# A change to a kernel

A Trainium2 kernel in Tile. Each change is traced through the code before it is run; then its result is given, and at the end why.

## The inputs

From the reference program:

~~~python
D_MODEL = 1024
BATCH = 1
SEQ = 512
DEPTH = 2
HEAD_DIM = 64
N_Q_HEADS = 8
N_KV_HEADS = 2
GQA_GROUP = N_Q_HEADS // N_KV_HEADS
WINDOW = 128
ROPE_THETA = 10000.0
RET_HEADS = 4
RET_QK_DIM = 128
RET_V_DIM = 2 * RET_QK_DIM
RET_CHUNK = 128
RET_THETA = 10000.0
D_FF = 4 * D_MODEL
EPS = 1e-6
ATT_Q = N_Q_HEADS * HEAD_DIM
ATT_KV = N_KV_HEADS * HEAD_DIM
RET_QK = RET_HEADS * RET_QK_DIM
RET_V = RET_HEADS * RET_V_DIM
SPLIT_SIZES = (ATT_Q, ATT_KV, ATT_KV, RET_QK, RET_QK, RET_V, RET_V, D_MODEL, D_MODEL)
W_IN = sum(SPLIT_SIZES)
SPLIT_POINTS = tuple(int(v) for v in np.cumsum(SPLIT_SIZES)[:-1])
GRID_W = 64
CTX_LEN = 256
D_MIX = D_MODEL
D_MLSTM = D_MIX // 2
D_NA = D_MIX - D_MLSTM
H_MLSTM = D_MLSTM // HEAD_DIM
H_NA = D_NA // HEAD_DIM
N_GATE = 4 * H_MLSTM
D_IN = 4 * D_MLSTM + 3 * D_NA + N_GATE
MLSTM_CHUNK = 64
NA_ROWS_MAX = 8
NA_COLS = 16
D_FF_2 = 4 * D_MODEL
N_MOD = 6
ROPE_BASE = 10000.0
F_BIAS_LO = 3.0
F_BIAS_HI = 6.0
_drawn_inputs = setup_inputs
def setup_inputs(seed=0):
    out = dict(first_inputs(seed))
    for name, value in second_inputs(seed + 1).items():
        if name != "x":
            out[name + "_2"] = value
    return out
def setup_inputs(seed=0):
    import zlib
    import numpy as np
    out = dict(_drawn_inputs(seed))
    spreads = {}
    factors = {'sinks': 6.938,
     'norm1_g_2': 5.777,
     'mlstm_norm_g_2': 8.0,
     'rpb_2': 8.0,
     'norm2_g_2': 4.381,
     'final_g_2': 2.844}
    for name, (base, spread) in spreads.items():
        noise = np.random.default_rng([zlib.crc32(name.encode()), seed]).standard_normal(out[name].shape)
        drawn = base * np.exp(spread * noise) if base else spread * noise
        out[name] = jnp.asarray(drawn.astype(out[name].dtype))
    for name, factor in factors.items():
        out[name] = (out[name] * factor).astype(out[name].dtype)
    return out
~~~

## The kernel

This version passes the check below. Parts that the changes do not touch are left out, as marked.

~~~python
import itertools
import numpy as np
import concourse.bass as bass
from concourse import mybir
F32 = mybir.dt.float32
F32R = mybir.dt.float32r
AF = mybir.ActivationFunctionType
ALU = mybir.AluOpType
AX = mybir.AxisListType
PSUM = bass.MemoryType.PSUM
NEG = -1.0e30
EPS = 1e-6
T = 512
D = 1024
KT = 8
NU = 53
FF = 4096
Z_IN = 6912
def host_constants():
    c = {}
    c["c_id"] = np.eye(128, dtype=np.float32)
    pos = np.arange(T, dtype=np.float64)
# ... lines 23 to 30 left out
    ret = np.stack([np.cos(ang), np.sin(ang) * sgn[:, None]], 1)
    c["c_rot"] = np.concatenate([rope, ret], 1).astype(np.float32)
    q = np.arange(128)[:, None]
    k = np.arange(256)[None]
    rel = q + 128 - k
    c["c_band"] = np.where((rel >= 0) & (rel < 128), 0.0, NEG).astype(np.float32)
    lg = np.log(1.0 - 2.0 ** (-5.0 - np.arange(4)))
    j = np.arange(128)[:, None]
    i = np.arange(T)[None]
    d = np.where(i >= j, np.exp(lg[:, None, None] * np.maximum(i - j, 0)[None]), 0.0)
    c["c_dec"] = np.ascontiguousarray((d * 128.0 ** -0.5).transpose(1, 0, 2)).astype(np.float32)
    tok = np.arange(T)
    invf = 10000.0 ** (-np.arange(16) / 16.0)
    ang = np.concatenate([invf[:, None] * (tok // 64)[None], invf[:, None] * (tok % 64)[None]], 0)
    ang = ang[p % 32]
    sgn = np.where((p % 64) < 32, -1.0, 1.0)
    c["c_axial"] = np.stack([np.cos(ang), np.sin(ang) * sgn[:, None]], 1).astype(np.float32)
    s = np.arange(128)[:, None]
    t = np.arange(128)[None]
    c["c_tri"] = np.stack([np.where(t >= s, 0.0, NEG), np.where(t <= s, 0.0, NEG)], 1).astype(np.float32)
    rst = np.ones((64, T))
    rst[:32, 0::128] = 0.0
    rst[32:, 127::128] = 0.0
    c["c_rst"] = rst.astype(np.float32)
    sel = np.zeros((64, 8, 128))
    for pr in range(4):
        for d in range(2):
            for m in range(128):
                sel[32 * d + 2 * pr + m // 64, 2 * pr + d, m] = 1.0
    c["c_sel"] = sel.astype(np.float32)
    qc = (np.arange(128) % 16)[:, None]
    def win(lo, kc):
        return np.where((kc >= lo) & (kc <= lo + 15), 0.0, NEG)
    def patch(c0, w):
        return np.tile(np.arange(c0, c0 + w), 8)[None]
    first = np.maximum(qc, 8)
    last = np.minimum(qc, 8)
    c["c_win"] = np.concatenate([win(first, patch(16, 16)), win(first, patch(8, 8)),
                                 win(qc, patch(0, 16)), win(qc, patch(16, 16)),
                                 win(last, patch(0, 16)), win(last, patch(16, 8))], 1).astype(np.float32)
    return c
def lay_out(a):
    r = np.pad(np.asarray(a), ((0, 0), (0, 0), (0, 0), (8, 8)))
    return np.ascontiguousarray(r[:, :, ::-1, ::-1])
def woven(main, nmain, side, nside):
    j = 0
    for i, _ in enumerate(main):
        while side is not None and j * nmain < (i + 1) * nside:
            j += 1
            if next(side, StopIteration) is StopIteration:
                side = None
        yield
    if side is not None:
        yield from side
def weave(main, nmain, side, nside):
    run(woven(main, nmain, side, nside))
def run(*gens):
    for g in gens:
        for _ in g:
            pass
def staged(n, *stages):
    for i in range(n + len(stages) - 1):
        for d in reversed(range(len(stages))):
            if 0 <= i - d < n:
                stages[d](i - d)
        yield
def chain(*gens):
    for g in gens:
        yield from g
class Net:
    def __init__(self, tc, A, out):
        self.tc = tc
        self.nc = tc.nc
        self.A = A
        self.out = out
        self.n = 0
        self.marks = None
    def mark(self, label):
        if self.marks is not None:
            self.marks.append((self.nc.next_id(), label))
    def nm(self, base):
        self.n += 1
        return f"{base}_{self.n}"
    def pool(self, name, bufs=1, space=None):
        if space is None:
            return self.tc.tile_pool(name=name, bufs=bufs)
        return self.tc.tile_pool(name=name, bufs=bufs, space=space)
    def t(self, pool, shape, dt=F32, tag=None, bufs=None):
        tag = tag or self.nm("t")
        kw = {} if bufs is None else {"bufs": bufs}
        return pool.tile(shape, dt, name=self.nm(tag), tag=tag, **kw)
    def u(self, n=T, dt=F32):
        return self.t(self.up, [128, T], dt, "u")[:, :n]
    def ps(self, tag):
        return self.t(self.pp[tag], [128, 512], F32, tag)
    def packed(self, n):
        while True:
            if n == T:
                yield self.u()
            else:
                two = self.u()
                yield two[:, 0:n]
                yield two[:, n : 2 * n]
    def pair(self, n):
        if n == T:
            return self.u(T, F32R), self.u(T, F32R)
        t = self.u(T, F32R)
        return t[:, 0:n], t[:, n : 2 * n]
    def split(self, src, n=T, into=None):
        nc = self.nc
        hi, lo = into or self.pair(n)
        nc.scalar.activation(hi, src, AF.Copy)
        nc.vector.tensor_tensor(lo, src, hi.bitcast(F32), op=ALU.subtract)
        return hi, lo
    def scaled_split(self, src, g):
        nc = self.nc
        hi, lo = self.pair(T)
        nc.scalar.activation(hi, src, AF.Copy, scale=g)
        nc.vector.scalar_tensor_tensor(lo, src, g, hi.bitcast(F32), op0=ALU.mult, op1=ALU.subtract)
        return hi, lo
    def w_load(self, ap, kt, cols):
        st = self.t(self.wp, [128, 2048], F32, "wst", 2)
        v = st[:, : kt * cols].rearrange("p (k c) -> p k c", k=kt)
        self.nc.sync.dma_start(out=v, in_=ap.rearrange("(k p) c -> p k c", p=128))
        return v
    def w_split(self, v, kt, cols):
        nc = self.nc
        hi = self.t(self.wp, [128, 1024], F32R, "whi", 3)
        lo = self.t(self.wp, [128, 1024], F32R, "wlo", 3)
        h = hi[:, : kt * cols].rearrange("p (k c) -> p k c", k=kt)
        l = lo[:, : kt * cols].rearrange("p (k c) -> p k c", k=kt)
        nc.scalar.activation(h, v, AF.Copy)
        nc.vector.tensor_tensor(l, v, h.bitcast(F32), op=ALU.subtract)
        return h, l
    def w_tiles(self, ap, kt):
        C = ap.shape[1]
        per = 2048 // (kt * 128)
        for c0 in range(0, C, per * 128):
            n = min(per * 128, C - c0)
            v = self.w_load(ap[:, c0 : c0 + n], kt, n)
            for j in range(0, n, 128):
                yield self.w_split(v[:, :, j : j + 128], kt, 128)
    def mm3(self, ps, wh, wl, xh, xl, first, last):
        mm = self.nc.tensor.matmul
        mm(out=ps, lhsT=wh, rhs=xh, start=first, stop=False)
        mm(out=ps, lhsT=wh, rhs=xl, start=False, stop=False)
        mm(out=ps, lhsT=wl, rhs=xh, start=False, stop=last)
    def gemm_t(self, w, xs, n, kt, order=None):
        wh, wl = w
        ps = self.ps("g")[:, :n]
        order = list(order or range(kt))
        for k in order:
            self.mm3(ps, wh[:, k], wl[:, k], xs[k][0], xs[k][1], k == order[0], k == order[-1])
        return ps
    def products(self, ap, xs, n, kt, sink, order=None):
        for i, w in enumerate(self.w_tiles(ap, kt)):
            sink(i, self.gemm_t(w, xs, n, kt, order))
            yield
    def tok_products(self, ap, xs, nb, evac):
        cols = ap.shape[1]
        kper = 1024 // cols
# ... lines 192 to 195 left out
        mm = self.nc.tensor.matmul
        for b in range(nb):
# ... lines 198 to 206 left out
            yield
    def sq_acc(self, acc, src, first, n=T):
        nc = self.nc
        if first:
            nc.scalar.activation(acc, src, AF.Square)
        else:
            s = self.u(n)
            nc.scalar.activation(s, src, AF.Square)
            nc.vector.tensor_tensor(acc, acc, s, op=ALU.add)
    def rstd_cols(self, col, v, n):
        nc = self.nc
        sh = list(col.shape)
        m, s, y = [self.t(self.sp, [128, 16], F32, f"rs{i}", 2)[:, : sh[1]] for i in range(3)]
        nc.vector.tensor_scalar(m, v, 1.0 / n, EPS, op0=ALU.mult, op1=ALU.add)
        nc.scalar.activation(s, m, AF.Sqrt)
        nc.vector.reciprocal(s, s)
        nc.vector.tensor_tensor(y, s, s, op=ALU.mult)
        nc.vector.tensor_tensor(y, y, m, op=ALU.mult)
        nc.vector.tensor_scalar(y, y, -0.5, 1.5, op0=ALU.mult, op1=ALU.add)
        nc.vector.tensor_tensor(col, s, y, op=ALU.mult)
    def tok_sums(self, ps, accs, nb):
        mm = self.nc.tensor.matmul
        for b in range(nb):
            for i, a in enumerate(accs):
                mm(out=ps[:, b : b + 1], lhsT=a[:, b * 128 : (b + 1) * 128], rhs=self.ones[:, 0:1],
                   start=i == 0, stop=i == len(accs) - 1)
    def bcast(self, ps, col, nb):
        for b in range(nb):
            self.nc.tensor.matmul(out=ps[:, b * 128 : (b + 1) * 128],
                                  lhsT=col[:, b : b + 1].broadcast_to([128, 128]),
                                  rhs=self.ident, start=True, stop=True)
    def rms_end(self, acc, square=False, n=T):
        nc = self.nc
        nb = n // 128
# ... lines 241 to 250 left out
        row = self.u(n)
        nc.vector.tensor_copy(row, pb[:, :n])
        return col, row
    def transposes(self, srcs, n):
        for k in range(KT):
            ps = self.ps("g")
            for b in range(n // 128):
                self.nc.tensor.transpose(ps[:, b * 128 : (b + 1) * 128],
                                         srcs[b][k // 4][:, (k % 4) * 128 : (k % 4 + 1) * 128], self.ident)
            yield k, ps[:, :n]
    def load_tokens(self, ap, n):
        srcs = []
        for b in range(n // 128):
            srcs.append([self.u(), self.u()])
            for c in range(2):
                self.nc.sync.dma_start(out=srcs[b][c], in_=ap[b * 128 : (b + 1) * 128, c * T : (c + 1) * T])
        return srcs
    def get_x(self, d, n=T):
        src = self.packed(n)
        xs = []
        for k in range(KT):
            xs.append(next(src))
            self.nc.sync.dma_start(out=xs[k], in_=d[k])
        return xs
    def put_x(self, xs, d):
        for k in range(KT):
            self.nc.sync.dma_start(out=d[k], in_=xs[k])
    def swap_dma(self, dst, src, kind):
        dma = self.nc.sync.dma_start
        if kind == 0:
            for b in range(4):
                dma(out=dst[32 * b : 32 * b + 32], in_=src[32 * (b ^ 1) : 32 * (b ^ 1) + 32])
        else:
            dma(out=dst[0:128:2], in_=src[1:128:2])
            dma(out=dst[1:128:2], in_=src[0:128:2])
    def rotate(self, ps, cos, sin, kind):
        nc = self.nc
        z, zs = self.u(), self.u()
        nc.scalar.activation(z, ps, AF.Copy)
        self.swap_dma(zs, z, kind)
        nc.vector.tensor_tensor(z, z, cos, op=ALU.mult)
        nc.gpsimd.tensor_tensor(zs, zs, sin, op=ALU.mult)
        nc.vector.tensor_tensor(z, z, zs, op=ALU.add)
        return z
    def key_pairs(self, z, p0, n):
        nc = self.nc
        h2, l2 = self.pair(n)
        src = z[p0 : p0 + 64]
        nc.scalar.activation(h2[0:64], src, AF.Copy)
        nc.scalar.activation(h2[64:128], src, AF.Copy)
        same = h2[p0 : p0 + 64].bitcast(F32)
        nc.vector.tensor_tensor(l2[0:64], src, same, op=ALU.subtract)
        nc.vector.tensor_tensor(l2[64:128], src, same, op=ALU.subtract)
        return h2, l2
    def query_stack(self, z, p0, n, perm=None):
        nc = self.nc
        qs = self.u(n, F32R)
        o = 64 - p0
        src = z[p0 : p0 + 64]
        a, b = qs[p0 : p0 + 64], qs[o : o + 64]
        if perm is not None:
            src, a, b = perm(src, False), perm(a, True), perm(b, True)
        nc.scalar.activation(a, src, AF.Copy)
        nc.vector.tensor_tensor(b, src, a.bitcast(F32), op=ALU.subtract)
        return qs
    def consts(self):
        nc, A = self.nc, self.A
        cp = self.cp
        self.ident = self.t(cp, [128, 128])
        nc.sync.dma_start(out=self.ident, in_=A["c_id"])
        self.ones = self.t(cp, [128, 1])
        nc.gpsimd.memset(self.ones, 1.0)
    def attention(self, zq, zk, av, sink8, ao):
        nc = self.nc
        V = nc.vector
        mm = nc.tensor.matmul
        keys, qs, pairs, units = {}, {}, {}, {}
        def prep(p):
            if p % 2 == 0:
                keys[p // 2] = self.key_pairs(zk, 64 * (p // 2), T)
            qs[p] = [self.query_stack(zq[p], 64 * j, T) for j in range(2)]
        def scores(i):
            p, b = divmod(i, 4)
            if i == 0:
                prep(0)
            if b == 0:
                pairs[p] = [self.t(self.bp, [128, 4, 2], F32, tag, 3) for tag in ("mx", "den")]
            if b == 2 and p < 3:
                prep(p + 1)
            kh, kl = keys[p // 2]
            nb = 1 if b == 0 else 2
            nk = 128 * nb
            k0 = (b + 1 - nb) * 128
            S = self.ps("s").rearrange("p (j k) -> p j k", j=2)
            mx, den = pairs[p][:2]
            ss = self.u().rearrange("p (j k) -> p j k", j=2)
            nm = self.t(self.bp, [128, 2], F32, "nm", 3)
            for j in range(2):
                lq = qs[p][j][:, b * 128 : (b + 1) * 128]
                mm(out=S[:, j, :nk], lhsT=lq, rhs=kh[:, k0 : k0 + nk], start=True, stop=False)
                mm(out=S[:, j, :nk], lhsT=lq, rhs=kl[:, k0 : k0 + nk], start=False, stop=True)
            for j in range(2):
                V.tensor_tensor_reduce(ss[:, j, :nk], S[:, j, :nk], self.band[:, 256 - nk :], 1.0,
                                       sink8[:, 2 * p + j : 2 * p + j + 1], ALU.add, ALU.max, mx[:, b, j : j + 1])
            V.tensor_scalar(nm, mx[:, b], -0.125, None, op0=ALU.mult)
            for j in range(2):
                nc.scalar.activation(ss[:, j, :nk], ss[:, j, :nk], AF.Exp, bias=nm[:, j : j + 1], scale=0.125,
                                     accum_out=den[:, b, j : j + 1])
            units[i] = (nb, k0, ss)
        def turn(i):
            nb, k0, ss = units[i]
            pt = self.ps("t")
            for c in range(nb):
                for j in range(2):
                    nc.tensor.transpose(pt[:, (2 * c + j) * 128 : (2 * c + j + 1) * 128],
                                        ss[:, j, c * 128 : (c + 1) * 128], self.ident)
            P = self.u()
            if i % 2 == 0:
                nc.scalar.activation(P[:, : 256 * nb], pt[:, : 256 * nb], AF.Copy)
            else:
                V.tensor_copy(P[:, : 256 * nb], pt[:, : 256 * nb])
            units[i] = (nb, k0, P)
        def values(i):
            p, b = divmod(i, 4)
            nb, k0, P = units[i]
            if b == 0:
                pairs[p].append(self.na_pair())
            po = pairs[p][2]
            g = 64 * (p // 2)
            for j in range(2):
                for c in range(nb):
                    mm(out=po[:, b, j], lhsT=P[:, (2 * c + j) * 128 : (2 * c + j + 1) * 128],
                       rhs=av[:, k0 // 128 + c, g : g + 64], start=c == 0, stop=c == nb - 1)
            if b == 3:
                mx, den, _ = pairs[p]
                V.tensor_tensor(mx, sink8[:, 2 * p : 2 * p + 2].unsqueeze(1).broadcast_to([128, 4, 2]), mx, op=ALU.subtract)
                nc.scalar.activation(mx, mx, AF.Exp, scale=0.125)
                V.tensor_tensor(den, den, mx, op=ALU.add)
                pairs[p] = self.na_norm(po, den, 4)
        def finish(i):
            if i % 4 == 3:
                self.na_finish(pairs[i // 4], 4, None, ao)
# ... lines 393 to 431 left out
    def silu_gate(self, ps, row):
        nc = self.nc
        z, s = self.u(), self.u()
        nc.vector.tensor_tensor(z, ps, row, op=ALU.mult)
        nc.scalar.activation(s, z, AF.Sigmoid)
        nc.gpsimd.tensor_tensor(z, z, s, op=ALU.mult)
        return z
    def sig_gate(self, ps, row):
        nc = self.nc
        z = self.u()
        nc.vector.tensor_tensor(z, ps, row, op=ALU.mult)
        nc.scalar.activation(z, z, AF.Sigmoid)
        return z
    def mlp(self, w1, w2, xs, n, done, parts=4):
        nc = self.nc
        F = FF // parts
        for q in range(parts):
            us = []
            def up(i, ps):
                r = self.u(n)
                nc.scalar.activation(r, ps, AF.Relu)
                nc.vector.tensor_tensor(r, r, ps, op=ALU.mult)
                us.append(self.split(r, n))
            yield from self.products(w1[:, q * F : (q + 1) * F], xs, n, KT, up)
            yield from self.products(w2[q * F : (q + 1) * F, :], us, n, F // 128, lambda m, ps: done(q, m, ps))
# ... lines 457 to 487 left out
    def final_norm(self, xs, acc, hx):
        _, row = self.rms_end(acc)
        yield
        acc = self.u()
        for k in range(KT):
            self.nc.vector.scalar_tensor_tensor(xs[k], xs[k], self.gm[:, 4, k : k + 1], row, op0=ALU.mult, op1=ALU.mult)
            self.sq_acc(acc, xs[k], k == 0)
            yield
        yield from self.modulate(xs, acc, self.mods[0], 0, 0, T, hx)
        self.put_x(xs, self.xd)
# ... lines 498 to 501 left out
        col, row = self.rms_end(acc)
# ... lines 503 to 513 left out
        def projections():
            for h in range(4):
                for o in (768, 1280):
                    yield from self.products(
                        w_in[:, o + 128 * h : o + 128 * h + 128], hs, T, KT,
                        lambda i, ps: qk.append(self.split(self.rotate(ps, rot[:, 2], rot[:, 3], 1))))
                v = self.t(self.bp, [128, 4, 256], F32, "rv", 4)
                vs.append(v)
                yield from self.tok_products(
                    w_in[:, 1792 + 256 * h : 2048 + 256 * h], hs, 4,
                    lambda b, ps: nc.scalar.activation(v[:, b], ps, AF.Copy, scale=col[:, b : b + 1]))
# ... lines 525 to 529 left out
        def ret_gates(h):
            return self.products(w_in[:, 2816 + 256 * h : 3072 + 256 * h], hs, T, KT,
                                 lambda i, ps: gates.append(self.silu_gate(ps, row)))
        def mix_gates(m):
            for o in (3840, 4864):
                yield from self.products(w_in[:, o + 128 * m : o + 128 * m + 256], hs, T, KT,
                                         lambda i, ps: sg.append(self.sig_gate(ps, row)))
        def ret(h):
            return self.retention(h, qk[2 * h], qk[2 * h + 1], vs[h], lambda: gates[2 * h : 2 * h + 2], rt)
# ... lines 539 to 543 left out
        mx = []
# ... lines 545 to 565 left out
        hs = []
        def add_mix(m, ps):
            nc.vector.tensor_tensor(xs[m], xs[m], ps, op=ALU.add)
            hs.append(self.scaled_split(xs[m], gm[:, 2 + l, m : m + 1]))
            self.sq_acc(acc, xs[m], m == 0)
        run(self.products(A["w_out"][l], mx, T, KT, add_mix))
        _, r2 = self.rms_end(acc, square=True)
# ... lines 573 to 575 left out
        def done(q, m, ps):
            t = self.u()
            nc.vector.tensor_tensor(t, ps, r2, op=ALU.mult)
            nc.vector.tensor_tensor(xs[m], xs[m], t, op=ALU.add)
            if q == 3:
                if l == 0:
                    nxt.append(self.scaled_split(xs[m], gm[:, 1, m : m + 1]))
                self.sq_acc(acc2, xs[m], m == 0)
# ... lines 584 to 590 left out
    def store_x(self, xs, dst):
        nc = self.nc
        for b in range(4):
            for c in range(2):
                o = self.u()
                ps = self.ps("g")
                for k in range(4):
                    nc.tensor.transpose(ps[:, k * 128 : (k + 1) * 128], xs[4 * c + k][:, b * 128 : (b + 1) * 128], self.ident)
                nc.vector.tensor_copy(o, ps)
                nc.sync.dma_start(out=dst[b * 128 : (b + 1) * 128, c * T : (c + 1) * T], in_=o)
    def vec_cols(self):
        nc, A = self.nc, self.A
        self.vc = self.t(self.cp, [128, 2, 128])
        rows = self.u()
# ... lines 605 to 657 left out
        _, row = self.rms_end(acc, n=n)
# ... lines 659 to 680 left out
        bias = self.t(self.bp, [128, 1], F32, "gb", 2)
# ... lines 682 to 686 left out
    def gate_rows(self, ps, bias, n, m0, res):
        nc = self.nc
        nch = n // 128
        V = nc.vector
        row = lambda: self.u(n)[0:64]
# ... lines 692 to 698 left out
        nc.scalar.activation(e, e, AF.Exp, scale=-1.0)
        s = row()
        V.tensor_scalar(s, e, 2.0, None, op0=ALU.add)
        V.reciprocal(s, s)
        V.tensor_tensor(s, s, e, op=ALU.mult)
        V.tensor_tensor(e, s, s, op=ALU.mult)
# ... lines 705 to 709 left out
        V.scalar_tensor_tensor(p, p, 1.0, s, op0=ALU.add, op1=ALU.mult)
        V.tensor_scalar(fz, fz, 0.0, None, op0=ALU.min)
# ... lines 712 to 721 left out
        V.tensor_tensor_scan(m[fw], fz[fw], ig[fw], i_fw, op0=ALU.add, op1=ALU.max)
        V.tensor_tensor_scan(m[bw, ::-1], fz[bw, ::-1], ig[bw, ::-1], i_bw, op0=ALU.add, op1=ALU.max)
        V.tensor_tensor_scan(b[fw], rst[fw], fz[fw], 0.0, op0=ALU.mult, op1=ALU.add)
# ... lines 725 to 727 left out
        V.tensor_tensor(a, b, m, op=ALU.subtract)
# ... lines 729 to 745 left out
        V.tensor_tensor(g(tmp), g(a), mb(0), op=ALU.add)
# ... lines 747 to 763 left out
    def gate_cols(self, rows, n):
        nc = self.nc
        V = nc.vector
# ... lines 767 to 785 left out
    def mlstm_states(self, km, vaug, gates, C, n, st):
        nc = self.nc
        V = nc.vector
# ... lines 789 to 822 left out
    def mlstm_out(self, km, qm, vaug, gates, n, st, so, ys):
        nc = self.nc
        V = nc.vector
        dr, cols, _, _ = gates
# ... lines 827 to 830 left out
        def weights(i):
# ... lines 832 to 843 left out
            W = Ws[i] = self.u(n)
            nc.sync.dma_start(out=W, in_=dr[0, r : r + 1, :n].broadcast_to([128, n]))
            nc.gpsimd.tensor_tensor(g(W), g(W), self.tri[:, d].unsqueeze(1).broadcast_to([128, nch, 128]), op=ALU.add)
            for c in range(nch):
                cs = slice(128 * c, 128 * c + 128)
                nc.scalar.activation(W[:, cs], W[:, cs], AF.Exp, bias=cols[:, c, 0, d, h : h + 1])
        def scores(i):
            p, j, d = i // 4, i // 2 % 2, i % 2
            p0 = 64 * j
            if d == 0:
                S = Ss[i] = self.ps("s")
                for c in range(nch):
                    cs = slice(128 * c, 128 * c + 128)
                    nc.tensor.matmul(out=S[:, cs], lhsT=km[p][p0 : p0 + 64, cs], rhs=qm[p][p0 : p0 + 64, cs], start=True, stop=True)
            V.scalar_tensor_tensor(Ws[i], Ss[i - d][:, :n], 0.125, Ws[i], op0=ALU.mult, op1=ALU.mult)
        def outs(i):
            p, j, d = i // 4, i // 2 % 2, i % 2
            h, p0 = 2 * p + j, 64 * j
            W = Ws.pop(i)
            o = self.ps("t")[:, : 65 * nch].rearrange("p (c e) -> p c e", e=65)
            for c in range(nch):
                cs = slice(128 * c, 128 * c + 128)
                nc.tensor.matmul(out=o[:, c], lhsT=W[:, cs], rhs=vaug[:, c, h], start=True, stop=False)
                nc.tensor.matmul(out=o[:, c], lhsT=qw[p][d][p0 : p0 + 64, cs], rhs=St[p0 : p0 + 64, p, d, c], start=False, stop=True)
            den = self.t(self.bp, [128, 4], F32, "mden", 3)[:, :nch]
            V.scalar_tensor_tensor(den, o[:, :, 64], -1.0, cols[:, 0:nch, 3, d, h], op0=ALU.mult, op1=ALU.max)
# ... lines 870 to 874 left out
            H = Hs[p].rearrange("p (c j e) -> p c j e", j=2, e=64)
            dst = H[:, :, j]
            if d == 0:
                V.tensor_tensor(dst, o[:, :, 0:64], rb, op=ALU.mult)
            else:
                tv = self.u(n)[:, : 64 * nch].rearrange("p (c e) -> p c e", e=64)
                V.tensor_tensor(tv, o[:, :, 0:64], rb, op=ALU.mult)
                V.tensor_tensor(dst, dst, tv, op=ALU.add)
            if i % 4 == 3:
                self.head_norm(Hs[p], p, so, n)
        def turn(i):
            if i % 4 != 3:
                return
            ps = self.ps("t")
            for c in range(nch):
                nc.tensor.transpose(ps[:, 128 * c : 128 * c + 128], Hs[i // 4][:, 128 * c : 128 * c + 128], self.ident)
            ys.append(self.split(ps[:, :n], n))
        return staged(16, weights, lambda i: None, scores, outs, lambda i: None, turn)
    def head_norm(self, H, p, so, n):
        nc = self.nc
        V = nc.vector
        nch = n // 128
        nh = 2 * nch
        hv = H.rearrange("p (h e) -> p h e", e=64)
        wide = lambda ap: ap.unsqueeze(2).broadcast_to([128, nh, 64])
        mu, var, rs = [self.t(self.bp, [128, 8], F32, tag, 2)[:, :nh] for tag in ("mu", "var", "hrs")]
        V.tensor_reduce(mu, hv, axis=AX.X, op=ALU.add)
        V.tensor_scalar(mu, mu, -1.0 / 64, None, op0=ALU.mult)
        V.tensor_tensor(hv, hv, wide(mu), op=ALU.add)
        sq = self.u(n)
        nc.scalar.activation(sq, H, AF.Square)
        V.tensor_reduce(var, sq.rearrange("p (h e) -> p h e", e=64), axis=AX.X, op=ALU.add)
        for c in range(nch):
            cs = slice(128 * c, 128 * c + 128)
            nc.gpsimd.tensor_tensor(H[:, cs], H[:, cs], so[c][:, 128 * p : 128 * p + 128], op=ALU.mult)
        self.rstd_cols(rs, var, 64)
        V.tensor_tensor(hv, hv, wide(rs), op=ALU.mult)
    def out_gate(self, w, hs, n, l, so):
        nc = self.nc
        mg = self.u()
        nc.sync.dma_start(out=mg, in_=self.A["mlstm_norm_g_2"][l].unsqueeze(0).broadcast_to([128, T]))
        so += [self.u() for _ in range(n // 128)]
        for c0 in range(0, T, 256):
            yield from self.tok_products(
                w[:, 1536 + c0 : 1792 + c0], hs, n // 128,
                lambda b, ps: nc.scalar.activation(so[b][:, c0 : c0 + 256], ps, AF.Sigmoid))
        for b in range(n // 128):
            nc.gpsimd.tensor_tensor(so[b], so[b], mg, op=ALU.mult)
    def proj(self, w, hs, n, res, scale=1.0):
        src = self.packed(n)
        def sink(i, ps):
            res.append(next(src))
            self.nc.scalar.activation(res[-1], ps, AF.Copy, scale=scale)
        return self.products(w, hs, n, KT, sink)
    def v_aug(self, w, hs, n, st):
        nc = self.nc
        nch = n // 128
        va = st["va"] = self.t(self.bp, [128, 4, 8, 65], F32, "va", 1)[:, :nch]
        nc.gpsimd.memset(va[:, :, :, 64:65], 1.0)
        for c0 in range(0, T, 256):
            yield from self.tok_products(
                w[:, c0 : c0 + 256], hs, nch,
                lambda b, ps: nc.scalar.activation(va[:, b, c0 // 64 : c0 // 64 + 4, 0:64],
                                                   ps.rearrange("p (h e) -> p h e", e=64), AF.Copy))
    def na_pair(self, tag="o"):
        return self.ps(tag).rearrange("p (b j e) -> p b j e", j=2, e=64)
    def na_norm(self, po, den, nb):
        V = self.nc.vector
        V.reciprocal(den[:, 0:nb], den[:, 0:nb])
        ot = self.u(128 * nb)
        V.tensor_tensor(ot.rearrange("p (b e) -> p b e", e=64), po[:, 0:nb].rearrange("p b j e -> p (b j) e"),
                        den[:, 0:nb].rearrange("p b j -> p (b j)").unsqueeze(2).broadcast_to([128, 2 * nb, 64]), op=ALU.mult)
        return ot
    def na_finish(self, ot, nb, perm, ys):
        nc = self.nc
        n = 128 * nb
        pt = self.ps("t")
        for b in range(nb):
            nc.tensor.transpose(pt[:, 128 * b : 128 * b + 128], ot[:, 128 * b : 128 * b + 128], self.ident)
        hi, lo = self.pair(n)
        src = pt[:, :n]
        a, b_, s = (hi, lo, src) if perm is None else (perm(hi, False), perm(lo, False), perm(src, True))
        nc.scalar.activation(a, s, AF.Copy)
        nc.vector.tensor_tensor(b_, s, a.bitcast(F32), op=ALU.subtract)
        ys.append((hi, lo))
    def na_ctx(self, zq, zk, vc, ys):
        nc = self.nc
        mm = nc.tensor.matmul
        heads, pairs, units = {}, {}, {}
        def prep(h):
            heads[h] = (self.key_pairs(zk[h // 2], 64 * (h % 2), 256), self.query_stack(zq[h // 2], 64 * (h % 2), 256))
        def scores(i):
            h, b = divmod(i, 2)
            if i == 0:
                prep(0)
            if b == 0 and h < 7:
                prep(h + 1)
            if i % 4 == 0:
                pairs[h // 2] = [self.t(self.bp, [128, 4, 2], F32, "nden", 3)]
            (kh, kl), qs = heads[h]
            S = self.ps("s")[:, 0:256]
            lq = qs[:, 128 * b : 128 * b + 128]
            mm(out=S, lhsT=lq, rhs=kh, start=True, stop=False)
            mm(out=S, lhsT=lq, rhs=kl, start=False, stop=True)
            mx = self.t(self.bp, [128, 2], F32, "nmx", 3)[:, 0:1]
            nc.vector.tensor_reduce(mx, S, axis=AX.X, op=ALU.max)
            nc.vector.tensor_scalar(mx, mx, -1.0, None, op0=ALU.mult)
            P = units[i] = self.u(256)
            nc.scalar.activation(P, S, AF.Exp, bias=mx, accum_out=pairs[h // 2][0][:, b, h % 2 : h % 2 + 1])
        def turn(i):
            P = units[i]
            pt = self.ps("t")
            for c in range(2):
                nc.tensor.transpose(pt[:, 128 * c : 128 * c + 128], P[:, 128 * c : 128 * c + 128], self.ident)
            PT = units[i] = self.u(256)
            nc.vector.tensor_copy(PT, pt[:, 0:256])
        def values(i):
            h, b = divmod(i, 2)
            p, j = h // 2, h % 2
            PT = units.pop(i)
            if i % 4 == 0:
                pairs[p].append(self.na_pair())
            den, po = pairs[p]
            for c in range(2):
                mm(out=po[:, b, j], lhsT=PT[:, 128 * c : 128 * c + 128], rhs=vc[c][:, 64 * h : 64 * h + 64],
                   start=c == 0, stop=c == 1)
            if i % 4 == 3:
                pairs[p] = self.na_norm(po, den, 2)
        def finish(i):
            if i % 4 == 3:
                self.na_finish(pairs[i // 4], 2, None, ys)
        return staged(16, scores, turn, values, finish)
    def bias_table(self, l, h):
        nc = self.nc
        raw = self.t(self.bp, [128, 8, 32], F32, "braw", 2)
        rp = self.A["rpb_pad"]
        for qr in range(8):
            off = rp[l, h, qr, 0:1].offset
            src = bass.AP(rp.tensor, off, [[1, 16], [47, 8], [1, 32]])
            nc.sync.dma_start(out=raw[16 * qr : 16 * qr + 16], in_=src)
        tb = self.t(self.bp, [128, 640], F32, "btab", 2)
        rv = raw[:, ::-1, ::-1]
        o = 0
        for c0, w in ((16, 16), (8, 8), (0, 16), (16, 16), (0, 16), (16, 8)):
            d = lambda ap: ap[:, o : o + 8 * w].rearrange("p (r c) -> p r c", r=8)
            nc.gpsimd.tensor_tensor(d(tb), rv[:, :, c0 : c0 + w], d(self.win), op=ALU.add)
            o += 8 * w
        return tb
    def na_x(self, l, zq, zk, V, zkc, vc, ys):
        nc = self.nc
        mm = nc.tensor.matmul
        grid = lambda ap: ap.rearrange("p (r c) -> p r c", c=64)
        def perm(ap, out):
            if out:
                return ap.rearrange("p (b r c) -> p r b c", b=4, r=8)
            return ap.rearrange("p (r b c) -> p r b c", r=8, b=4)
        blocks = [(0, [(0, 8, 16), (3, 0, 8)]), (192, [(0, 8, 16), (1, 24, 16)]),
                  (192, [(1, 24, 16), (2, 40, 16)]), (448, [(2, 40, 16), (3, 56, 8)])]
        heads, pairs, units = {}, {}, {}
        def prep(h):
            p, p0 = h // 2, 64 * (h % 2)
            heads[h] = (self.key_pairs(zk[p], p0, T), self.key_pairs(zkc[p], p0, 256),
                        self.query_stack(zq[p], p0, T, perm), self.bias_table(l, h))
        def scores(i):
            h, b = divmod(i, 4)
            o, pieces = blocks[b]
            if i == 0:
                prep(0)
            if b == 1 and h < 7:
                prep(h + 1)
            if i % 8 == 0:
                pairs[h // 2] = [self.t(self.bp, [128, 4, 2], F32, "nden", 3)]
            (kh, kl), (ch, cl), qs, tb = heads[h]
            S = self.ps("s")
            lq = qs[:, 128 * b : 128 * b + 128]
            mm(out=S[:, 0:256], lhsT=lq, rhs=ch, start=True, stop=False)
            mm(out=S[:, 0:256], lhsT=lq, rhs=cl, start=False, stop=True)
            mx = self.t(self.bp, [128, 2], F32, "nmx", 3)
            nc.vector.tensor_reduce(mx[:, 0:1], S[:, 0:256], axis=AX.X, op=ALU.max)
            c1 = 256 + 8 * sum(w for _, _, w in pieces)
            if c1 == 512:
                c0 = pieces[0][1]
                view = lambda ap: grid(ap)[:, :, c0 : c0 + 32].rearrange("p r (j c) -> p j r c", j=2)
                mm(out=S[:, 256:512], lhsT=lq, rhs=view(kh), start=True, stop=False)
                mm(out=S[:, 256:512], lhsT=lq, rhs=view(kl), start=False, stop=True)
            else:
                q0 = 256
                for (_, c0, w) in pieces:
                    out = S[:, q0 : q0 + 8 * w]
                    mm(out=out, lhsT=lq, rhs=grid(kh)[:, :, c0 : c0 + w], start=True, stop=False)
                    mm(out=out, lhsT=lq, rhs=grid(kl)[:, :, c0 : c0 + w], start=False, stop=True)
                    q0 += 8 * w
            nc.vector.tensor_tensor_reduce(S[:, 256:c1], S[:, 256:c1], tb[:, o : o + c1 - 256], 1.0, mx[:, 0:1],
                                           ALU.add, ALU.max, mx[:, 1:2])
            nc.vector.tensor_scalar(mx[:, 1:2], mx[:, 1:2], -1.0, None, op0=ALU.mult)
            P = units[i] = self.u()
            nc.scalar.activation(P[:, :c1], S[:, :c1], AF.Exp, bias=mx[:, 1:2], accum_out=pairs[h // 2][0][:, b, h % 2 : h % 2 + 1])
        def rows(b):
            return (slice(0, 64), slice(0, 128), slice(0, 128), slice(64, 128))[b]
        def turn(i):
            b = i % 4
            P = units[i]
            ks = rows(b)
            pt = self.ps("t")
            for c in range(3):
                nc.tensor.transpose(pt[:, 128 * c : 128 * c + 128], P[:, 128 * c : 128 * c + 128], self.ident)
            PT = units[i] = self.u()
            if b in (1, 2):
                nc.tensor.transpose(pt[:, 384:512], P[:, 384:512], self.ident)
            else:
                mm(out=pt[ks, 384:512], lhsT=P[:, 384:448], rhs=self.ident, start=True, stop=True)
            nc.scalar.activation(PT[:, 0:192], pt[:, 0:192], AF.Copy)
            nc.vector.tensor_copy(PT[:, 192:384], pt[:, 192:384])
            nc.vector.tensor_copy(PT[ks, 384:512], pt[ks, 384:512])
        def values(i):
            h, b = divmod(i, 4)
            p = h // 2
            PT = units.pop(i)
            if i % 8 == 0:
                pairs[p].append(self.na_pair())
            den, po = pairs[p]
            out = po[:, b, h % 2]
            hs = slice(64 * h, 64 * h + 64)
            ks = rows(b)
            (v0, _, _), (v1, _, _) = blocks[b][1]
            mm(out=out, lhsT=PT[:, 0:128], rhs=vc[0][:, hs], start=True, stop=False)
            mm(out=out, lhsT=PT[:, 128:256], rhs=vc[1][:, hs], start=False, stop=False)
            mm(out=out, lhsT=PT[:, 256:384], rhs=V[v0][:, hs], start=False, stop=False)
            mm(out=out, lhsT=PT[ks, 384:512], rhs=V[v1][ks, hs], start=False, stop=True)
            if i % 8 == 7:
                pairs[p] = self.na_norm(po, den, 4)
        def finish(i):
            if i % 8 == 7:
                self.na_finish(pairs[i // 8], 4, perm, ys)
        return staged(32, scores, turn, values, finish)
    def na_values(self, w, hs, V):
        nc = self.nc
        zs = []
        def sink(i, ps):
            z = self.u()
            g = ps.rearrange("p (r c) -> p r c", c=64)
            nc.scalar.activation(z[:, 0:384].rearrange("p (b r c) -> p r b c", b=3, r=8),
                                 g[:, :, 8:56].rearrange("p r (b c) -> p r b c", c=16), AF.Copy)
            nc.vector.tensor_copy(z[:, 384:448].rearrange("p (r c) -> p r c", r=8), g[:, :, 0:8])
            nc.vector.tensor_copy(z[:, 448:512].rearrange("p (r c) -> p r c", r=8), g[:, :, 56:64])
            zs.append(z)
        yield from self.products(w, hs, T, KT, sink)
        for b in range(4):
            ps = self.ps("t")
            for i in range(4):
                nc.tensor.transpose(ps[:, 128 * i : 128 * i + 128], zs[i][:, 128 * b : 128 * b + 128], self.ident)
            V.append(self.u())
            nc.scalar.activation(V[b], ps, AF.Copy)
    def tok_values(self, w, hs, v):
        nc = self.nc
        v += [self.u() for _ in range(2)]
        for c0 in range(0, T, 256):
            yield from self.tok_products(w[:, c0 : c0 + 256], hs, 2,
                                         lambda b, ps: nc.scalar.activation(v[b][:, c0 : c0 + 256], ps, AF.Copy))
    def na_proj(self, l, hs, n, s, need_out=True):
        w = self.A["w_in_2"][l]
        s["k"], s["v"], s["q"] = [], [], []
        yield from self.proj(w[:, 2560:3072], hs, n, s["k"])
        if n == T:
            yield from self.na_values(w[:, 3072:3584], hs, s["v"])
        else:
            yield from self.tok_values(w[:, 3072:3584], hs, s["v"])
        if need_out:
            yield from self.proj(w[:, 2048:2560], hs, n, s["q"], 0.125)
    def ml_proj(self, l, hs, n, s, m0, need_out=True):
        nc, A = self.nc, self.A
        w = A["w_in_2"][l]
        gw, bias = self.gate_weights(w, l)
        ps = self.gemm_t(gw, hs, n, KT)
        rows = []
        gates = self.gate_rows(ps, bias, n, m0, rows)
        next(gates)
        yield
        if n == T:
            rope = [self.u(), self.u()]
            for i in range(2):
                nc.sync.dma_start(out=rope[i], in_=A["c_axial"][:, i])
        for nm, c0 in (("km", 512), ("qm", 0)):
            s[nm] = []
            if nm == "qm" and not need_out:
                continue
            if n == T:
                g = self.products(w[:, c0 : c0 + 512], hs, n, KT,
                                  lambda i, ps: s[nm].append(self.rotate(ps, rope[0], rope[1], 0)))
            else:
                g = self.proj(w[:, c0 : c0 + 512], hs, n, s[nm])
            if nm == "km":
                yield from woven(chain(g, self.v_aug(w[:, 1024:1536], hs, n, s)), 3, gates, 3)
                s["gates"] = self.gate_cols(rows, n)
            else:
                yield from g
    def ml_run(self, s, n, st, so=None, ys=None):
        m0C = st.get("C")
        yield from self.mlstm_states(s["km"], s["va"], s["gates"], m0C, n, st)
        if ys is not None:
            yield from self.mlstm_out(s["km"], s["qm"], s["va"], s["gates"], n, st, so, ys)
    def mix_out(self, l, xs, ys, mod, c, n):
        V = self.nc.vector
        acc = self.u(n)
        def add(m, ps):
            V.scalar_tensor_tensor(xs[m], ps, mod[:, 16 + m, c : c + 1], xs[m], op0=ALU.mult, op1=ALU.add)
            self.sq_acc(acc, xs[m], m == 0, n)
        return acc, self.products(self.A["w_out_2"][l], ys, n, KT, add, [4, 5, 6, 7, 0, 1, 2, 3])
    def mlp2(self, l, xs, hs, mod, c, n, acc, parts):
        V = self.nc.vector
        def done(q, m, ps):
            V.scalar_tensor_tensor(xs[m], ps, mod[:, 40 + m, c : c + 1], xs[m], op0=ALU.mult, op1=ALU.add)
            if q == parts - 1:
                self.sq_acc(acc, xs[m], m == 0, n)
        return self.mlp(self.A["w_mlp1_2"][l], self.A["w_mlp2_2"][l], hs, n, done, parts)
    def ctx_start(self):
        nc = self.nc
        self.cacc = self.u(256)
        src = self.packed(256)
        xc = []
        for k, ps in self.transposes(self.load_tokens(self.A["ctx_2"][0], 256), 256):
            xc.append(next(src))
            nc.vector.tensor_copy(xc[k], ps)
            self.sq_acc(self.cacc, xc[k], k == 0, 256)
        yield
        self.put_x(xc, self.cd)
        self.hc = []
        yield from self.modulate(xc, self.cacc, self.mods[0], 0, 1, 256, self.hc)
    def second_block(self, xs, acc):
        C = 256
        with self.pool("b2") as self.bp:
            self.tri = self.const_load("c_tri", [128, 2, 128])
            self.win = self.const_load("c_win", [128, 640])
            mods = self.mods
            hc = self.hc
            sc, stc, sx = {}, {}, {}
            ym, yn, so = [], [], []
            w = self.A["w_in_2"]
            self.mark("ctxna0")
            hx = []
            weave(self.na_proj(0, hc, C, sc), 12, self.final_norm(xs, acc, hx), 18)
            weave(chain(self.ml_proj(0, hc, C, sc, None), self.out_gate(w[0], hc, C, 0, so)), 17,
                  self.na_ctx(sc["q"], sc["k"], sc["v"], yn), 19)
            self.mark("xna0")
            weave(self.na_proj(0, hx, T, sx), 12, self.ml_run(sc, C, stc, so, ym), 25)
            xc = self.get_x(self.cd, C)
            cacc, g = self.mix_out(0, xc, ym + yn, mods[0], 1, C)
            run(g)
# ... lines 1223 to 1242 left out
            hx = []
            weave(chain(self.na_proj(1, hc, C, sc, False), self.ml_proj(1, hc, C, sc, None, False)), 8,
                  self.modulate(xs, xacc, mods[1], 0, 0, T, hx), 9)
            self.put_x(xs, self.xd)
# ... lines 1247 to 1261 left out
            for k in range(KT):
                self.nc.vector.scalar_tensor_tensor(xs[k], xs[k], self.vc[:, 1, 16 + k : 17 + k], row,
                                                    op0=ALU.mult, op1=ALU.mult)
            self.store_x(xs, self.out[0])
    def mix_in(self, l, ys):
        xs = self.get_x(self.xd)
        acc, g = self.mix_out(l, xs, ys, self.mods[l], 0, T)
        run(g)
        hx = []
        return xs, hx, self.modulate(xs, acc, self.mods[l], 1, 0, T, hx)
    def const_load(self, nm, sh):
        t = self.t(self.bp, sh)
        self.nc.sync.dma_start(out=t, in_=self.A[nm])
        return t
    def build(self):
        P = self.pool
        with P("cc") as self.cp, P("ww") as self.wp, P("hh") as self.hp, P("ss") as self.sp, P("uu", NU) as self.up, \
                P("dd", 1, bass.MemoryType.DRAM) as self.dp, \
                P("pg", 3, PSUM) as pg, P("ps", 2, PSUM) as ps, P("pt", 2, PSUM) as pt, P("po", 1, PSUM) as po:
            self.pp = {"g": pg, "s": ps, "t": pt, "o": po}
            self.xd = [self.t(self.dp, [128, T]) for _ in range(KT)]
            self.cd = [self.t(self.dp, [128, 256]) for _ in range(KT)]
            self.second_block(*self.first_block())
def kernel(**inputs):
# ... lines 1286 to 1293 left out
    for name, a in given.items():
        arrays[f"in_{name}"] = a
        aps[name] = nc.dram_tensor(f"in_{name}", a.shape, mybir.dt.from_np(a.dtype), kind="ExternalInput").ap()
    out = nc.dram_tensor("out_0", (1, T, D), F32, kind="ExternalOutput").ap()
# ... lines 1298 to 1302 left out
~~~

## The check

Each version is built for the chip and then run in the instruction-level simulator with its race detector on. The run must end, and the outputs must be finite and agree with the reference within bounds. A version can fail by a data race, a semaphore race, a deadlock, NaN or inf, wrong values, a read of memory that it has not written, or a refusal by the build. The simulator fills memory that was never written with NaN and refuses most reads of bytes that still belong to an earlier tile. Tile gives a tile its slot at its first write; tiles of one tag take their slots in the order in which the code first writes them, while other ready work may be reordered; a deadlock over slots is found when the kernel is built.

## Change 1, to the kernel above

~~~diff
--- before.py
+++ after.py
@@ -65,9 +65,10 @@
         return np.tile(np.arange(c0, c0 + w), 8)[None]
     first = np.maximum(qc, 8)
     last = np.minimum(qc, 8)
-    c["c_win"] = np.concatenate([win(first, patch(16, 16)), win(first, patch(8, 8)),
+    none = np.full((128, 64), NEG)
+    c["c_win"] = np.concatenate([win(first, patch(16, 16)), win(first, patch(8, 8)), none,
                                  win(qc, patch(0, 16)), win(qc, patch(16, 16)),
-                                 win(last, patch(0, 16)), win(last, patch(16, 8))], 1).astype(np.float32)
+                                 win(last, patch(0, 16)), none, win(last, patch(16, 8))], 1).astype(np.float32)
     return c
 def lay_out(a):
     r = np.pad(np.asarray(a), ((0, 0), (0, 0), (0, 0), (8, 8)))
@@ -889,7 +890,7 @@
             for c in range(nch):
                 nc.tensor.transpose(ps[:, 128 * c : 128 * c + 128], Hs[i // 4][:, 128 * c : 128 * c + 128], self.ident)
             ys.append(self.split(ps[:, :n], n))
-        return staged(16, weights, lambda i: None, scores, outs, lambda i: None, turn)
+        return staged(16, weights, lambda i: None, scores, lambda i: None, outs, lambda i: None, lambda i: None, turn)
     def head_norm(self, H, p, so, n):
         nc = self.nc
         V = nc.vector
@@ -1012,10 +1013,10 @@
             off = rp[l, h, qr, 0:1].offset
             src = bass.AP(rp.tensor, off, [[1, 16], [47, 8], [1, 32]])
             nc.sync.dma_start(out=raw[16 * qr : 16 * qr + 16], in_=src)
-        tb = self.t(self.bp, [128, 640], F32, "btab", 2)
+        tb = self.t(self.bp, [128, 768], F32, "btab", 2)
         rv = raw[:, ::-1, ::-1]
         o = 0
-        for c0, w in ((16, 16), (8, 8), (0, 16), (16, 16), (0, 16), (16, 8)):
+        for c0, w in ((16, 16), (8, 8), (8, 8), (0, 16), (16, 16), (0, 16), (8, 8), (16, 8)):
             d = lambda ap: ap[:, o : o + 8 * w].rearrange("p (r c) -> p r c", r=8)
             nc.gpsimd.tensor_tensor(d(tb), rv[:, :, c0 : c0 + w], d(self.win), op=ALU.add)
             o += 8 * w
@@ -1028,8 +1029,13 @@
             if out:
                 return ap.rearrange("p (b r c) -> p r b c", b=4, r=8)
             return ap.rearrange("p (r b c) -> p r b c", r=8, b=4)
-        blocks = [(0, [(0, 8, 16), (3, 0, 8)]), (192, [(0, 8, 16), (1, 24, 16)]),
-                  (192, [(1, 24, 16), (2, 40, 16)]), (448, [(2, 40, 16), (3, 56, 8)])]
+        def patch(ap, v0, v1):
+            ap = grid(ap)
+            if v1 < 3:
+                return [(256, ap[:, :, 16 * v0 + 8 : 16 * v0 + 40].rearrange("p r (j c) -> p j r c", j=2))]
+            outer = bass.AP(ap.tensor, ap.offset, [ap.ap[0], [56, 2], [64, 8], [1, 8]])
+            return [(128, ap[:, :, 16 * v0 + 8 : 16 * v0 + 24]), (128, outer)]
+        blocks = [(0, 0, 3), (256, 0, 1), (256, 1, 2), (512, 2, 3)]
         heads, pairs, units = {}, {}, {}
         def prep(h):
             p, p0 = h // 2, 64 * (h % 2)
@@ -1037,7 +1043,7 @@
                         self.query_stack(zq[p], p0, T, perm), self.bias_table(l, h))
         def scores(i):
             h, b = divmod(i, 4)
-            o, pieces = blocks[b]
+            o, v0, v1 = blocks[b]
             if i == 0:
                 prep(0)
             if b == 1 and h < 7:
@@ -1051,41 +1057,24 @@
             mm(out=S[:, 0:256], lhsT=lq, rhs=cl, start=False, stop=True)
             mx = self.t(self.bp, [128, 2], F32, "nmx", 3)
             nc.vector.tensor_reduce(mx[:, 0:1], S[:, 0:256], axis=AX.X, op=ALU.max)
-            c1 = 256 + 8 * sum(w for _, _, w in pieces)
-            if c1 == 512:
-                c0 = pieces[0][1]
-                view = lambda ap: grid(ap)[:, :, c0 : c0 + 32].rearrange("p r (j c) -> p j r c", j=2)
-                mm(out=S[:, 256:512], lhsT=lq, rhs=view(kh), start=True, stop=False)
-                mm(out=S[:, 256:512], lhsT=lq, rhs=view(kl), start=False, stop=True)
-            else:
-                q0 = 256
-                for (_, c0, w) in pieces:
-                    out = S[:, q0 : q0 + 8 * w]
-                    mm(out=out, lhsT=lq, rhs=grid(kh)[:, :, c0 : c0 + w], start=True, stop=False)
-                    mm(out=out, lhsT=lq, rhs=grid(kl)[:, :, c0 : c0 + w], start=False, stop=True)
-                    q0 += 8 * w
-            nc.vector.tensor_tensor_reduce(S[:, 256:c1], S[:, 256:c1], tb[:, o : o + c1 - 256], 1.0, mx[:, 0:1],
+            c = 256
+            for (n, hi), (_, lo) in zip(patch(kh, v0, v1), patch(kl, v0, v1)):
+                mm(out=S[:, c : c + n], lhsT=lq, rhs=hi, start=True, stop=False)
+                mm(out=S[:, c : c + n], lhsT=lq, rhs=lo, start=False, stop=True)
+                c += n
+            nc.vector.tensor_tensor_reduce(S[:, 256:512], S[:, 256:512], tb[:, o : o + 256], 1.0, mx[:, 0:1],
                                            ALU.add, ALU.max, mx[:, 1:2])
             nc.vector.tensor_scalar(mx[:, 1:2], mx[:, 1:2], -1.0, None, op0=ALU.mult)
             P = units[i] = self.u()
-            nc.scalar.activation(P[:, :c1], S[:, :c1], AF.Exp, bias=mx[:, 1:2], accum_out=pairs[h // 2][0][:, b, h % 2 : h % 2 + 1])
-        def rows(b):
-            return (slice(0, 64), slice(0, 128), slice(0, 128), slice(64, 128))[b]
+            nc.scalar.activation(P, S, AF.Exp, bias=mx[:, 1:2], accum_out=pairs[h // 2][0][:, b, h % 2 : h % 2 + 1])
         def turn(i):
-            b = i % 4
             P = units[i]
-            ks = rows(b)
             pt = self.ps("t")
-            for c in range(3):
+            for c in range(4):
                 nc.tensor.transpose(pt[:, 128 * c : 128 * c + 128], P[:, 128 * c : 128 * c + 128], self.ident)
             PT = units[i] = self.u()
-            if b in (1, 2):
-                nc.tensor.transpose(pt[:, 384:512], P[:, 384:512], self.ident)
-            else:
-                mm(out=pt[ks, 384:512], lhsT=P[:, 384:448], rhs=self.ident, start=True, stop=True)
-            nc.scalar.activation(PT[:, 0:192], pt[:, 0:192], AF.Copy)
-            nc.vector.tensor_copy(PT[:, 192:384], pt[:, 192:384])
-            nc.vector.tensor_copy(PT[ks, 384:512], pt[ks, 384:512])
+            nc.scalar.activation(PT[:, 0:224], pt[:, 0:224], AF.Copy)
+            nc.vector.tensor_copy(PT[:, 224:512], pt[:, 224:512])
         def values(i):
             h, b = divmod(i, 4)
             p = h // 2
@@ -1095,18 +1084,15 @@
             den, po = pairs[p]
             out = po[:, b, h % 2]
             hs = slice(64 * h, 64 * h + 64)
-            ks = rows(b)
-            (v0, _, _), (v1, _, _) = blocks[b][1]
-            mm(out=out, lhsT=PT[:, 0:128], rhs=vc[0][:, hs], start=True, stop=False)
-            mm(out=out, lhsT=PT[:, 128:256], rhs=vc[1][:, hs], start=False, stop=False)
-            mm(out=out, lhsT=PT[:, 256:384], rhs=V[v0][:, hs], start=False, stop=False)
-            mm(out=out, lhsT=PT[ks, 384:512], rhs=V[v1][ks, hs], start=False, stop=True)
+            _, v0, v1 = blocks[b]
+            for c, v in enumerate((vc[0], vc[1], V[v0], V[v1])):
+                mm(out=out, lhsT=PT[:, 128 * c : 128 * c + 128], rhs=v[:, hs], start=c == 0, stop=c == 3)
             if i % 8 == 7:
                 pairs[p] = self.na_norm(po, den, 4)
         def finish(i):
             if i % 8 == 7:
                 self.na_finish(pairs[i // 8], 4, perm, ys)
-        return staged(32, scores, turn, values, finish)
+        return staged(32, scores, lambda i: None, turn, lambda i: None, values, finish)
     def na_values(self, w, hs, V):
         nc = self.nc
         zs = []
@@ -1204,7 +1190,7 @@
         C = 256
         with self.pool("b2") as self.bp:
             self.tri = self.const_load("c_tri", [128, 2, 128])
-            self.win = self.const_load("c_win", [128, 640])
+            self.win = self.const_load("c_win", [128, 768])
             mods = self.mods
             hc = self.hc
             sc, stc, sx = {}, {}, {}
~~~

### Trace

1. The hunks in order.
 - `c_win`: two `none` strips of 64 columns; width 640 becomes 768.
 - `mlstm_out`: eight stages instead of six; `outs` moves from delay 3 to 4, `turn` from 5 to 7. Tag `u` lives longer.
 - `bias_table`: `btab` grows to 768 and there are eight pieces.
 - `na_x`: `patch` and new `blocks`, with a hand-built access pattern `outer`.
 - `scores`: every block is 512 columns wide in bank `s`, and `P` is fully written.
 - `turn`: four full transposes into bank `t`, with copies split at 224.
 - `values`: four 128-row matmuls into `o`.
 - `na_x` staging: delays 0, 2, 4, 5 instead of 0, 1, 2, 3.
 - `self.win` load: [128, 768].

2. Does the table line up with the offsets? In `c_win`, block 0 is 128 + 64 + 64 = 256; the middle part is 128 + 128, ending at 512; the last part is 128 + 64 + 64, ending at 768. The list in `bias_table`, with `o += 8 * w`, gives the ends 128, 192, 256, 384, 512, 640, 704, 768. `blocks` uses 0, 256, 256, 512, and each reads `tb[:, o : o + 256]`, so the last read ends at 768. The filler `(8, 8)` reads columns 8 to 15 of the 32 in `rv`, the reversed view of `raw`, which the DMA wrote. All three lists agree.

3. Does `patch` give the keys that the table expects? Block 0: `16 * v0 + 8 : 16 * v0 + 24` is 8:24, as the old `(0, 8, 16)` was. Block 3: 40:56, as the old `(2, 40, 16)` was. Block 1 is 8:40 and block 2 is 24:56, equal to the old `c0 : c0 + 32`. `outer` visits 56j + 64r + c, so columns 0 to 7 for j=0 and 56 to 63 for j=1, each as 8 rows of 8.
 In block 0, columns 0 to 7 meet the real piece `patch(8, 8)` and columns 56 to 63 meet `none`. In block 3, columns 0 to 7 meet `none` and 56 to 63 meet `patch(16, 8)`. That is the right side in both cases.

4. Is `outer` legal and in bounds? `kh` and `kl` come from `pair(T)`, two whole [128, 512] F32R tiles, so the offset is the tile's start and the dtype is unchanged. The largest index is 56 + 448 + 7 = 511. The partition step is copied from `ap.ap[0]`; the Trainium skill's SBUF page says that later dims are steps inside the partition, and these stay inside the row of 512. The operand has three free dims, like the old `p j r c` view. Both halves of `kh` are written: `h2[0:64]` and `h2[64:128]`. It names the tile's own tensor, so the printed code gives Tile the bytes to track.

5. Do the accumulation groups in bank `s` survive? The order is the context pair on 0:256, then for block 0 hi/lo on 256:384, then hi/lo on 384:512. Each `start=True` clears bits over the bank, as the PSUM page states, but only after the previous group has had its second matmul. PE writes land in issue order, so no open group loses bits. The reduction of S[:, 0:256] by VectorE shares the bank with PE; Tile serialises same-bank pairs of two engines.

6. Do masked columns give zeros? `S + tb` there is about -1e30; the running max starts from `mx[:, 0:1]`, a finite context maximum, so `mx[:, 1:2]` is finite. Exp of about -1e30 is 0, so the 64 extra columns add 0 to the accumulated denominator. No inf arises: -1e30 is within fp32.

7. Does every byte read by `turn` and `values` have a writer? `P` is written over all 512 columns from a fully written `S`: 256 + 128 + 128, or 256 + 256. Four transposes fill `pt` 0 to 511. ScalarE copies 0:224 and VectorE copies 224:512, with no gap; both read one bank, and Tile orders the two.
 `values` then reads all 128 rows of `V[3]`. `na_values` writes `z` at 0:384, 384:448 and 448:512, so the transposed `V[3]` has 64 rows of columns 0 to 7 followed by 64 rows of columns 56 to 63. That matches `outer`'s order, and the unwanted half meets zero weights times finite values.

8. Python state under the new `na_x` delays. At trip 0 only `scores(0)` runs; trip 2 runs `turn(0)`; trip 4 runs `values(0)`; trip 5 `finish(0)`. At trip 4, `values(0)` runs before `turn(2)` and `scores(4)`. `units[i]` is keyed per i, so deeper flight overwrites nothing. The last trip is 36, `finish(31)`. `pairs[0]` becomes the `na_norm` result at trip 11 (`values(7)`) and is read by `finish(7)` at trip 12.
 The `nden` tile of pair 1 starts at trip 8 and that of pair 2 at trip 16; pair 0's last use is trip 11. At most two are live, of 3 slots. Tag `o`: pair 0's `po` is last read at trip 11, and pair 1's is first written at trip 12, so one slot serves. `nmx` lives inside `scores`, and tags `s` and `t` are filled and emptied within a stage.

9. `mlstm_out`: `scores` still uses `Ss[i - d]` on adjacent trips, so tag `s` lifetime is unchanged. `Ws[i]` lives from trip i to i+4, four tiles rather than three. `Hs[p]` is read last by `turn` at trip 4p+10; pair p+1 starts `outs` at 4p+8 and pair p+2 at 4p+12, so at most two overlap. Before, the overlap was also two (4p+7 against 4p+8). The making of `qw` and of `Hs` is left out; a `qw` pair is now needed one trip longer, to 4p+7.

10. Can `u` with 53 slots run dry? `na_x` adds about one or two extra `P` tiles and one or two `PT` tiles; `mlstm_out` adds one `W`, part of an `H` overlap and perhaps some `qw`. Growth is about three to five tiles at a peak. A deadlock needs every slot held by tiles whose last reader comes later in code order than the blocked write. The weaves around `na_x` and the x `ml_run` are among the omitted lines of `second_block`, so the peak cannot be formed. This stays open as a risk without evidence of failure.

11. Space: `btab` grows by 2 × 512 bytes and `win` by 512 bytes, 1.5 KiB per partition. The large printed pools are 53 × 2 KiB = 106 KiB for `u` and 40 KiB for the weights, which leaves room below about 208 KiB unless the unseen tiles are very large.

12. Weave counts: `woven` drains the side with `yield from side`, and a main longer than `nmain` only takes the side sooner, so changed yield counts lose no steps.

13. Weighing: the arithmetic, masks, layouts and writes agree at every block. The riskiest new access is `outer`, closed by its last index 511 and by `z[:, 448:512]` holding the same order. The remaining threat is a slot deadlock on `u` in unseen weaves. The forecast is a pass.

Verdict before the run: it passes the check (chance of passing: 77 in 100).

### Result

The version passed the check.

## Why change 1 passed

A near version failed with a data race:

~~~text
PsumBankConflict: PSUM bank conflict (core 0): PE WRITE(o_2954_16106) and the earlier PE WRITE(o_2954_16106) both use PSUM bank 7, partitions 0-31, and nothing orders them: the earlier instruction is PE instruction #9741 and engine PE is only synchronized with PE instructions through #9736. PSUM collision: two Tensor Engine matmuls from different row tiles (stationary operands at SBUF partitions 64 and 0, tiling mode 64x128) write the same PSUM bank quadrant (partitions 0-127 and 0-127) without ordering. The PE array runs different row tiles of one tiling mode concurrently; on trn2 this is NRT error 1004 (PSUM_COLLISION) at 4 or more fp32 columns per matmul and silently wrong sums at 1-2 col [cut]
~~~

From that version to this one (the hunks that bear on the fault; 5 others are left out):

~~~diff
--- before.py
+++ after.py
@@ -1052,39 +1058,22 @@
             mx = self.t(self.bp, [128, 2], F32, "nmx", 3)
             nc.vector.tensor_reduce(mx[:, 0:1], S[:, 0:256], axis=AX.X, op=ALU.max)
-            c1 = 256 + 8 * sum(w for _, _, w in pieces)
-            if c1 == 512:
-                c0 = pieces[0][1]
-                view = lambda ap: grid(ap)[:, :, c0 : c0 + 32].rearrange("p r (j c) -> p j r c", j=2)
-                mm(out=S[:, 256:512], lhsT=lq, rhs=view(kh), start=True, stop=False)
-                mm(out=S[:, 256:512], lhsT=lq, rhs=view(kl), start=False, stop=True)
-            else:
-                q0 = 256
-                for (_, c0, w) in pieces:
-                    out = S[:, q0 : q0 + 8 * w]
-                    mm(out=out, lhsT=lq, rhs=grid(kh)[:, :, c0 : c0 + w], start=True, stop=False)
-                    mm(out=out, lhsT=lq, rhs=grid(kl)[:, :, c0 : c0 + w], start=False, stop=True)
-                    q0 += 8 * w
-            nc.vector.tensor_tensor_reduce(S[:, 256:c1], S[:, 256:c1], tb[:, o : o + c1 - 256], 1.0, mx[:, 0:1],
+            c = 256
+            for (n, hi), (_, lo) in zip(patch(kh, v0, v1), patch(kl, v0, v1)):
+                mm(out=S[:, c : c + n], lhsT=lq, rhs=hi, start=True, stop=False)
+                mm(out=S[:, c : c + n], lhsT=lq, rhs=lo, start=False, stop=True)
+                c += n
+            nc.vector.tensor_tensor_reduce(S[:, 256:512], S[:, 256:512], tb[:, o : o + 256], 1.0, mx[:, 0:1],
                                            ALU.add, ALU.max, mx[:, 1:2])
             nc.vector.tensor_scalar(mx[:, 1:2], mx[:, 1:2], -1.0, None, op0=ALU.mult)
             P = units[i] = self.u()
-            nc.scalar.activation(P[:, :c1], S[:, :c1], AF.Exp, bias=mx[:, 1:2], accum_out=pairs[h // 2][0][:, b, h % 2 : h % 2 + 1])
-        def rows(b):
-            return (slice(0, 64), slice(0, 128), slice(0, 128), slice(64, 128))[b]
+            nc.scalar.activation(P, S, AF.Exp, bias=mx[:, 1:2], accum_out=pairs[h // 2][0][:, b, h % 2 : h % 2 + 1])
         def turn(i):
-            b = i % 4
             P = units[i]
-            ks = rows(b)
             pt = self.ps("t")
-            for c in range(3):
+            for c in range(4):
                 nc.tensor.transpose(pt[:, 128 * c : 128 * c + 128], P[:, 128 * c : 128 * c + 128], self.ident)
             PT = units[i] = self.u()
-            if b in (1, 2):
-                nc.tensor.transpose(pt[:, 384:512], P[:, 384:512], self.ident)
-            else:
-                mm(out=pt[ks, 384:512], lhsT=P[:, 384:448], rhs=self.ident, start=True, stop=True)
-            nc.scalar.activation(PT[:, 0:192], pt[:, 0:192], AF.Copy)
-            nc.vector.tensor_copy(PT[:, 192:384], pt[:, 192:384])
-            nc.vector.tensor_copy(PT[ks, 384:512], pt[ks, 384:512])
+            nc.scalar.activation(PT[:, 0:224], pt[:, 0:224], AF.Copy)
+            nc.vector.tensor_copy(PT[:, 224:512], pt[:, 224:512])
         def values(i):
             h, b = divmod(i, 4)
@@ -1096,10 +1085,7 @@
             out = po[:, b, h % 2]
             hs = slice(64 * h, 64 * h + 64)
-            ks = rows(b)
-            (v0, _, _), (v1, _, _) = blocks[b][1]
-            mm(out=out, lhsT=PT[:, 0:128], rhs=vc[0][:, hs], start=True, stop=False)
-            mm(out=out, lhsT=PT[ks, 384:512], rhs=V[v1][ks, hs], start=False, stop=False)
-            mm(out=out, lhsT=PT[:, 128:256], rhs=vc[1][:, hs], start=False, stop=False)
-            mm(out=out, lhsT=PT[:, 256:384], rhs=V[v0][:, hs], start=False, stop=True)
+            _, v0, v1 = blocks[b]
+            for c, v in enumerate((vc[0], vc[1], V[v0], V[v1])):
+                mm(out=out, lhsT=PT[:, 128 * c : 128 * c + 128], rhs=v[:, hs], start=c == 0, stop=c == 3)
             if i % 8 == 7:
                 pairs[p] = self.na_norm(po, den, 4)
~~~

The easiest place to break was `values`, which writes four units per head into one `o` bank. The near version has `mm(out=out, lhsT=PT[ks, 384:512], rhs=V[v1][ks, hs], start=False, stop=False)`, with `ks` rows 0:64 in block 0 and 64:128 in block 3. These are two row tiles of the 64x128 mode, and the message names partitions 64 and 0 in bank 7.

The pair is likely block 3 of an even head, then block 0 of the next head, in the same `po`. The hunks printed do not touch the staging, and the five left out are accounted for by `c_win`, `bias_table`, `blocks`, the unpacking in `scores` and the `self.win` load, so the near version should have delays 0, 2, 4, 5 too. `values(i+1)` waits on `turn(i+1)`, issued at trip i+3, while `values(i)` runs at trip i+4; that wait cannot order the two.

The original kernel's `staged(32, scores, turn, values, finish)` issues `turn(i+1)` just after `values(i)`, so the copies' wait covers `values(i)`.

Now `lhsT=PT[:, 128 * c : 128 * c + 128]` uses all 128 rows, so no two row tiles exist there. The extra 64 rows get zero weights through `none`. The deciding rule is in the message and the PSUM skill page: different row tiles must not write one bank at the same time.

On a chip. No chip run of this version is shown, and a pass in the simulator leaves that open.

The trace in hindsight. The forecast was right. Step 7 decided the data side: all 128 rows of `V[3]` are written and the unwanted half meets zero weights. The trace never asked which row tiles write bank `o`, though step 8 has the trips needed: `values(0)` at trip 4 and `turn(2)` after it. Step 13 therefore named `outer` as the riskiest access and missed the hazard that the full-height matmuls remove. Step 10 rested on left-out weaves and an unformed peak; the pass settles that the 53 `u` slots do not deadlock in this build. Step 9 left the making of `qw` open, and the pass settles its slots likewise.

To carry over. When stages are spread further apart, check whether matmuls on different 64-row tiles that write one PSUM bank still have a wait between them, such as one through the transpose and copy that used to fall between.
